# A change to a kernel

A Trainium2 kernel in raw Bass. Each change is traced through the code before it is run; then its result is given, and at the end why.

## The inputs

From the reference program:

~~~python
D_MODEL = 1024
BATCH = 1
SEQ = 256
DEPTH = 1
CTX_LEN = 256
GRID_W = 64
D_CONV = 1024
CONV_W = 3
N_Q_HEADS = 8
N_KV_HEADS = 2
HEAD_DIM = 128
GROUP = N_Q_HEADS // N_KV_HEADS
ROPE_THETA = 10000.0
D_FF = 2816
Q_BLOCK = 128
EPS = 1e-6
N_MOD = 9
Q_W = N_Q_HEADS * HEAD_DIM
KV_W = N_KV_HEADS * HEAD_DIM
PIECE_WIDTHS = (D_CONV, D_CONV, D_CONV, Q_W, KV_W, KV_W, 2 * D_MODEL)
D_IN = int(sum(PIECE_WIDTHS))
SPLITS = tuple(int(s) for s in np.cumsum(PIECE_WIDTHS)[:-1])
DEPTH_2 = 2
CHUNK = 64
A_HEADS = 4
A_WIDTH = D_MODEL
A_HEAD_DIM = A_WIDTH // A_HEADS
CONV_WIDTH = 4
B_HEADS = 8
B_WIDTH = D_MODEL
B_HEAD_DIM = B_WIDTH // B_HEADS
SB_BLOCK = 128
POOL_WINDOWS = (2, 4, 8, 16)
C_GROUPS = len(POOL_WINDOWS)
C_WIDTH = 2 * D_MODEL
C_GROUP_DIM = C_WIDTH // C_GROUPS
N_EVEN = (DEPTH_2 + 1) // 2
N_ODD = DEPTH_2 // 2
EVEN_SPLITS = [A_WIDTH] * 5 + [A_HEADS] * 2 + [B_WIDTH] * 4
EVEN_IN = sum(EVEN_SPLITS)
EVEN_OUT = A_WIDTH + B_WIDTH
ODD_IN = 2 * C_WIDTH
def setup_inputs(seed=0):
    out = dict(first_inputs(seed))
    for name, value in second_inputs(seed + 1).items():
        if name != "x":
            out[name + "_2"] = value
    return out
def setup_inputs(seed=0):
    import zlib
    import numpy as np
    out = dict(_drawn_inputs(seed))
    spreads = {}
    factors = {'q_norm_g': 8.0,
     'k_norm_g': 8.0,
     'post_norm_g_2': 2.909,
     'bias_i_2': 64.0,
     'head_norm_g_2': 4.2}
    for name, (base, spread) in spreads.items():
        noise = np.random.default_rng([zlib.crc32(name.encode()), seed]).standard_normal(out[name].shape)
        drawn = base * np.exp(spread * noise) if base else spread * noise
        out[name] = __import__('jax').numpy.asarray(drawn.astype(out[name].dtype))
    for name, factor in factors.items():
        out[name] = (out[name] * factor).astype(out[name].dtype)
    return out
~~~

## The kernel

This version passes the check below. Parts that the changes do not touch are left out, as marked.

~~~python
from contextlib import ExitStack
import numpy as np
import concourse.bass as bass
from concourse import mybir
F32 = mybir.dt.float32
F32R = mybir.dt.float32r
ALU = mybir.AluOpType
ACT = mybir.ActivationFunctionType
AX = mybir.AxisListType.X
D = 1024
T = 256
DFF = 2816
EPS = 1e-6
NEG = -1e30
WR = 6
SR = 4
LOOK = 3
NS = 6
LANES = 3
LAG = 2
VEC = {}
_at = 0
for _name, _n in (("n1", 8), ("n2", 8), ("n3", 8), ("fin", 8), ("pre0", 8), ("pre1", 8), ("post0", 8),
                  ("post1", 8), ("hn", 8), ("conv", 24), ("bmod", 72), ("cqk", 64), ("psc", 16),
                  ("qg", 1), ("kg", 1), ("c", 16), ("bi", 1), ("bf", 1)):
    VEC[_name] = (_at, _at + _n)
    _at += _n
NVEC = _at
# ... lines 29 to 35 stand in the diff
def constants():
    c = np.zeros((128, NCON), np.float32)
    def put(name, a):
        c[:, CON[name][0]:CON[name][0] + a.shape[1]] = a
# ... lines 40 to 43 left out
    perm = np.zeros((128, 128), np.float32)
    perm[swap, p] = 1.0
# ... lines 46 to 50 left out
    sel = np.zeros((128, 4, 128), np.float32)
# ... lines 52 to 56 left out
    row = (t // 64).astype(np.float32)[None, :] * inv[:, None]
    col = (t % 64).astype(np.float32)[None, :] * inv[:, None]
    put("cos", np.concatenate([np.cos(row), np.cos(row), np.cos(col), np.cos(col)], 0).astype(np.float32))
    put("sin", np.concatenate([-np.sin(row), np.sin(row), -np.sin(col), np.sin(col)], 0).astype(np.float32))
    cnt = []
# ... lines 62 to 67 stand in the diff
        self.sem, self.n, self.ops, self.seen = sem, 0, [], {}
    def wait(self, toks):
        for s, v in toks:
            if self.seen.get(id(s), 0) < v:
                self.seen[id(s)] = v
                self.ops.append(lambda e, s=s, v=v: e.wait_ge(s, v))
    def __call__(self, fn, *toks, mark=True):
        self.wait(toks)
        if not mark:
# ... lines 77 to 83 stand in the diff
    def play(self, e):
        for op in self.ops:
            op(e)
class Ring:
# ... lines 88 to 97 stand in the diff
        self.free[i] = list(toks)
class Act:
    def __init__(self, h, l):
        self.h, self.l, self.tok = h, l, [[] for _ in range(h.shape[1])]
def build_program(nc, w, out):
    with ExitStack() as ctx:
        def sem(name):
            return ctx.enter_context(nc.semaphore(name))
        def sbuf(st, name, shape, dt=F32):
            return st.enter_context(nc.sbuf_tensor(name, shape, dt))
        pe, act, dve, pool = (Queue(sem(f"s_{n}")) for n in ("pe", "act", "dve", "pool"))
        sp = Queue(None)
        s_w = [sem(f"s_w{i}") for i in range(WR)]
        s_in = [sem(f"s_in{i}") for i in range(6)]
        s_out = sem("s_out")
        V = sbuf(ctx, "V", [128, NVEC])
        C = sbuf(ctx, "C", [128, NCON])
# ... lines 115 to 120 left out
        TS = sbuf(ctx, "TS", [128, NS, 512])
        SQ = sbuf(ctx, "SQ", [128, 3, 512])
        RS = sbuf(ctx, "RS", [128, 2, 512])
        MOD = sbuf(ctx, "MOD", [128, 72, 2])
# ... lines 125 to 131 stand in the diff
        def con(name, a=0, b=None, rows=128):
            s, e = CON[name]
            return C[0:rows, s + a:(e if b is None else s + b)]
        fg = Ring([P[:, i, :] for i in range(4)])
        bg = Ring([P[:, i, :] for i in range(4, 7)])
        ts = Ring([TS[:, i, :] for i in range(NS)])
        sq = Ring([SQ[:, i, :] for i in range(3)])
        rs = Ring([RS[:, i, :] for i in range(2)])
        NB = P[:, 7, :]
        nb_free = [[]]
        def load(i, dst, src, q=act):
            q(lambda e: e.dma_start(dst, src).then_inc(s_in[i], 16), mark=False)
            return (s_in[i], 16)
        t_v = load(0, V[:, :], w["vecs"])
        t_c = load(1, C[:, :], w["consts"])
        t_x = load(2, X[:, :, 256:512], w["xt"].rearrange("(k p) t -> p k t", p=128))
        t_cx = load(3, X[:, :, 0:256], w["ctxt"].rearrange("(k p) t -> p k t", p=128))
        class Stream:
# ... lines 150 to 156 left out
            def pump(self):
                while self.loaded < len(self.specs) and (
# ... lines 159 to 163 left out
                    sp.wait(self.wfree.get(i - WR, []))
                    sp(lambda e, s=s, src=src, nk=nk, n=n: e.dma_start(W[:, s, 0:nk, 0:n], src)
                       .then_inc(s_w[s], 16), mark=False)
                    self.tok[i] = (s_w[s], 16 * (i // WR + 1))
                    self.loaded += 1
            def prep(self):
                self.pump()
                while (self.split < self.loaded and self.split < self.used + LOOK + 1):
                    i = self.split
                    src, nk, raw = self.specs[i]
# ... lines 174 to 186 stand in the diff
                    self.split += 1
                    self.pump()
            def take(self):
                self.prep()
                i = self.used
                self.used += 1
                assert i < self.split, "a chunk that isn't ready"
                if self.specs[i][2]:
                    return i, W[:, i % WR, 0:self.specs[i][1], :], None, [self.tok[i]]
                s, h, l, toks = self.slot[i]
                return i, h, l, toks
            def done(self, i, tok):
                if self.specs[i][2]:
                    self.wfree[i] = [tok]
                else:
                    self.hl.give(self.slot[i][0], tok)
                self.prep()
        st = Stream()
        prog = []
        back = []
        turn_at = [0]
        def tick():
            while back:
                i = turn_at[0] % min(LANES, len(back))
                try:
                    next(back[i])
                    turn_at[0] = i + 1
                    return
                except StopIteration:
                    back.pop(i)
                    turn_at[0] = i
# ... lines 218 to 220 left out
        def chunks_of(wt, r0, nk, c0, n=256, raw=False):
            out_ = []
            k = 0
            while k < nk:
                m = min(4, nk - k)
                src = wt[r0 + k * 128:r0 + (k + m) * 128, c0:c0 + n].rearrange("(t p) c -> p t c", p=128)
                out_.append((src, m, raw))
                k += m
            return out_
        def gemm(wt, r0, nk, c0, xa, cols, evict, transposed=True, x0=0):
            specs = chunks_of(wt, r0, nk, c0)
            a, b = cols
            def run():
                x = xa()
                ng = 2 if transposed else (b - a) // 128
                slots = [fg.take() for _ in range(ng)]
                k0 = 0
                for src, m, _ in specs:
                    i, h, l, toks = st.take()
                    pe.wait(toks)
                    for j in range(ng):
                        _, ps, free = slots[j]
                        pe.wait(free)
                        for k in range(m):
                            kk = k0 + k
                            pe.wait(x.tok[x0 + kk])
                            last = kk == nk - 1
                            if transposed:
                                o = ps[:, 0:b - a]
                                trip = [(h[:, k, j * 128:j * 128 + 128], x.h[:, x0 + kk, a:b]),
                                        (h[:, k, j * 128:j * 128 + 128], x.l[:, x0 + kk, a:b]),
                                        (l[:, k, j * 128:j * 128 + 128], x.h[:, x0 + kk, a:b])]
                            else:
                                o = ps[:, 0:256]
                                ta = a + j * 128
                                trip = [(x.h[:, x0 + kk, ta:ta + 128], h[:, k, :]),
                                        (x.h[:, x0 + kk, ta:ta + 128], l[:, k, :]),
# ... lines 258 to 264 stand in the diff
                            tok = t
                            give = evict(j, o, tok)
                            fg.give(slots[j][0], *give)
                    st.done(i, pe.now())
# ... lines 269 to 274 stand in the diff
            th = act(lambda e: e.activation(h, src, ACT.Copy), *toks)
            tl = dve(lambda e: e.tensor_tensor(l, src, h.bitcast(F32), ALU.subtract), th, *toks)
            return [th, tl]
        class Stats:
            def __init__(self, n, cols):
                self.n, self.i, self.cols = n, 0, cols
                self.o = NB[:, 0:cols]
                self.late = []
            def add(self, srcs, toks):
                s, q, free = sq.take()
                c = 0
                for src, scale in srcs:
                    d = q[:, c:c + src.shape[1]]
                    c += src.shape[1]
                    t = act(lambda e, d=d, src=src, scale=scale: e.activation(d, src, ACT.Square, scale=scale), *toks, *free)
                self.late.append((s, q[:, 0:self.cols], t))
                if len(self.late) > LAG:
                    self.sum()
            def sum(self):
                s, q, t = self.late.pop(0)
                f, g = self.i == 0, self.i == self.n - 1
                if f:
                    pe.wait(nb_free[0])
                self.t = pe(lambda e, o=self.o: e.matmul(o, con("one"), q, start=f, stop=g), t, t_c)
                sq.give(s, self.t)
                self.i += 1
            def finish(self):
# ... lines 302 to 317 stand in the diff
            t1 = dve(lambda e, tmp=tmp: e.scalar_tensor_tensor(tmp, xap, scale, r, ALU.mult, ALU.mult), rtok, *xtok, *tf)
            if shift is None:
                toks = split(tmp, h, l, t1, *free)
            else:
                th = act(lambda e, tmp=tmp: e.activation(h, tmp, ACT.Identity, bias=shift), t1, *free)
                tl = dve(lambda e, tmp=tmp: e.scalar_tensor_tensor(l, tmp, shift, h.bitcast(F32), ALU.add, ALU.subtract), th,
                         *free)
                toks = [th, tl]
# ... lines 326 to 374 stand in the diff
        x_tok = [[t_x, t_cx] for _ in range(8)]
        pe_mark = {"hx": []}
        def norm_mod(n, i, both):
            def run():
                a = 0 if both else 256
                stt = xs.pop("st", None)
                if stt is None:
                    stt = Stats(8, 512 - a)
                    for k in range(8):
                        stt.add([(X[:, k, a:512], 1.0)], x_tok[k])
                stt.finish()
                s, r, t, _ = stt.rstd(D)
                free = pe_mark["hx"]
                for k in range(8):
                    hx.tok[k] = []
                    for v, (ca, cb) in ((0, (256, 512)), (1, (0, 256)))[:2 if both else 1]:
# ... lines 391 to 397 stand in the diff
            a = 0 if both else 256
            nt = 512 - a
# ... lines 400 to 417 left out
            def ev_x(m0, f0):
                def evict(j, ps, tok):
# ... lines 420 to 426 stand in the diff
                    if f0 == 12:
                        square(k)
                    return toks
                return evict
            for f0, f1 in ((0, 12), (12, 22)):
                def mark():
                    hid_free[0] = [pe.now()]
                call(mark)
# ... lines 435 to 440 stand in the diff
                pe_mark["hx"] = [pe.now()]
            call(end)
        def square_of(a):
            def square(k):
                if k == 0:
                    xs["st"] = Stats(8, 512 - a)
                xs["st"].add([(X[:, k, a:512], 1.0)], x_tok[k])
            return square
        def square_twice(k):
# ... lines 450 to 459 stand in the diff
            def run():
                s = ExitStack()
                ph["st"] = s
# ... lines 463 to 477 stand in the diff
            s = ExitStack()
            ph["st"] = s
# ... lines 480 to 496 left out
        def ev_copy(dst, key, base=0):
            def evict(j, ps, tok):
                t = act(lambda e: e.activation(m[dst][:, base + j, 0:ps.shape[1]], ps, ACT.Copy), tok, *m["f"])
                m[key][base + j] = t
# ... lines 501 to 535 stand in the diff
            pts = {}
            def score(i):
                h, j = i // 2, i % 2
# ... lines 539 to 545 stand in the diff
                pi, p, pf = ts.take()
                t = act(lambda e: e.activation(p, ps, ACT.Exp, bias=sm[:, 1:2], scale=sc, accum_out=sm[:, 2:3]),
# ... lines 548 to 568 left out
            def gather(h):
# ... lines 570 to 573 left out
                for c in range(4):
                    tp = pe(lambda e, c=c: e.matmul(o, m["v"][:, c, kv * 128:kv * 128 + 128], pt[:, c, :],
                                                    start=c == 0, stop=c == 3), m["vt"][c], *toks, *bf)
                m["pring"].give(ri, tp)
                si, tmp, tf = ts.take()
                t = act(lambda e: e.activation(tmp[:, 0:T], o, ACT.Copy), tp, *tf)
# ... lines 580 to 592 stand in the diff
                turn(i)
                yield
# ... lines 595 to 607 stand in the diff
                ui, u, uf = m["uring"].take()
                t = act(lambda e: e.activation(u[:, 1:T + 1], ps, ACT.Copy), tok, *uf)
# ... lines 610 to 612 left out
        def ev_vc(base):
            def evict(j, ps, tok):
                k = base + j
                ui, u, t = cg.pop(k)
                tu = dve(lambda e: e.tensor_tensor(u[:, 1:T + 1], u[:, 1:T + 1], ps, ALU.mult), tok, t)
                si, y, sf = ts.take()
# ... lines 619 to 625 stand in the diff
                return [tu]
            return evict
# ... lines 628 to 674 left out
        call(drain)
# ... lines 676 to 694 left out
        def marks():
            pe_mark["hx"] = [pe.now()]
        call(marks)
        def ev_res(base):
# ... lines 699 to 705 stand in the diff
            return evict
# ... lines 707 to 714 stand in the diff
            stt = xs.pop("st")
            stt.finish()
# ... lines 717 to 732 stand in the diff
            rs.give(s1, x_tok[7][0])
            for k in range(8):
                hx.tok[k] = normed(X[:, k, 256:512], x_tok[k], r2, tb, vec("pre0", k), None,
# ... lines 736 to 738 left out
            def run():
                stt = Stats(8, T)
                for k in range(8):
                    stt.add([(X[:, k, 256:512], 1.0)], x_tok[k])
                stt.finish()
                s, r, t, _ = stt.rstd(D)
                for k in range(8):
                    hx.tok[k] = normed(X[:, k, 256:512], x_tok[k], r, t, vec(gain, k), None,
                                       XH[:, k, 256:512], XL[:, k, 256:512], *pe_mark["hx"])
                rs.give(s, *hx.tok[7])
# ... lines 749 to 751 left out
        WAB = w["w_in_ab_2"]
        def open_even():
# ... lines 754 to 763 left out
            for n in names:
                b = sbuf(s, f"E{n}", [128, 2, 2, T])
# ... lines 766 to 773 stand in the diff
            e["gz"] = dve(lambda en: en.memset(e["g"][:, :, :], 0.0), *f)
        call(open_even)
        def gate_rows():
            specs = []
# ... lines 778 to 780 left out
            def run():
                fi, ps, free = bg.take()
                fi2, ps2, free2 = bg.take()
                pe.wait(free + free2)
                for c in range(2):
                    i, a, _, toks = st.take()
                    pe.wait(toks)
                    for k in range(4):
                        kk = 4 * c + k
                        pe.wait(hx.tok[kk])
# ... lines 791 to 799 stand in the diff
                ig, lf, t2 = G[:, 0, 128:384], G[:, 1, 128:384], G[:, 2, 128:384]
                bi = V[0:4, VEC["bi"][0]:VEC["bi"][1]]
                bf = V[0:4, VEC["bf"][0]:VEC["bf"][1]]
                ti = dve(lambda en, ps=ps: en.tensor_scalar(ig, ps[0:4, 0:T], bi, None, ALU.add), t, e["gz"])
                tf = dve(lambda en: en.tensor_scalar(lf, ps2[0:4, 0:T], bf, None, ALU.add), t, e["gz"])
# ... lines 805 to 824 left out
                tm = dve(lambda en: en.tensor_tensor(G[:, 5, 128:384], G[:, 4, 128:384], G[:, 1, 128:384],
                                                     ALU.subtract), tn)
# ... lines 827 to 833 stand in the diff
                e["att"] = t
            prog.append((specs, run))
        gate_rows()
        def ev_conv(name, h):
            def evict(j, ps, tok):
                if j == 0:
                    e[name, h] = [*e["buf"][name].take(), []]
                _, b, free, toks = e[name, h]
                ch = (0 if name == "q" else 8) + 2 * h + j
                ci, u, cf = e["cr"].take()
                t0 = act(lambda en: en.activation(u[:, 3:T + 3], ps, ACT.Copy), tok, *cf)
                si, y, sf = ts.take()
# ... lines 846 to 852 stand in the diff
                ta = act(lambda en, y=y: en.activation(o, y, ACT.Tanh, scale=0.5), t, *free)
                t = dve(lambda en, y=y: en.scalar_tensor_tensor(o, o, 1.0, y, ALU.add, ALU.mult), ta)
                ts.give(si, t)
# ... lines 856 to 878 left out
        def mlstm(h):
# ... lines 880 to 891 left out
            t0 = dve(lambda en: en.tensor_tensor(wt[:, 0:128], p1[:, 0:128], con("nca"), ALU.add), tm, *wf)
            t1 = dve(lambda en: en.tensor_tensor(wt[:, 256:384], p1[:, 128:256], con("nca"), ALU.add), tm)
# ... lines 894 to 920 left out
            pe.wait(f4 + vt)
# ... lines 922 to 933 left out
            t = dve(lambda en, dn=dn: en.tensor_tensor(dn, dn, ex[:, 0, :], ALU.max), t, td)
            e["br"].give(ei, t)
            t = dve(lambda en, dn=dn: en.reciprocal(dn, dn), t)
# ... lines 937 to 943 stand in the diff
            e["br"].give(di, ta)
            tok = [dve(lambda en, j=j: en.scalar_tensor_tensor(hh[:, j, :], og[:, j, :], 1.0, hh[:, j, :],
                                                               ALU.add, ALU.mult), tok[j], *ot) for j in range(2)]
            e["buf"]["o"].give(oi, *tok)
            yield
# ... lines 949 to 956 stand in the diff
            ri, r, t3, t1 = Stats(1, T).rstd(256, p5[:, 0:T], tp)
# ... lines 958 to 964 stand in the diff
                e["y"].tok[c] = split(hh[:, j, :], e["y"].h[:, c, :], e["y"].l[:, c, :], t, *e["f"])
            rs.give(ri, t)
# ... lines 967 to 969 left out
        def stick(g):
# ... lines 971 to 1001 left out
            for j, (b, p, li, ln, wi, zz, t, tp, wf) in enumerate(heads):
# ... lines 1003 to 1014 left out
                b3, p3, f3 = bg.take()
                pe(lambda en, p3=p3, zz=zz, j=j: en.matmul(p3[:, 0:T], v[:, 0, j * 128:j * 128 + 128], zz[:, 0:T],
                                                           start=True, stop=False), t, *vt, *f3, mark=False)
                tn = pe(lambda en, p3=p3, zz=zz, j=j: en.matmul(p3[:, 128:256], v[:, 1, j * 128:j * 128 + 128],
                                                                zz[:, T:384], start=False, stop=True))
# ... lines 1020 to 1026 stand in the diff
                e["y"].tok[c] = split(tmp, e["y"].h[:, c, :], e["y"].l[:, c, :], t, *e["f"])
                ts.give(si, *e["y"].tok[c])
                yield
# ... lines 1030 to 1032 left out
        for h in range(4):
# ... lines 1034 to 1038 left out
            call(drain)
            call(lambda h=h: back.append(mlstm(h)))
        for g in range(4, 8):
# ... lines 1042 to 1046 left out
            call(drain)
            call(lambda g=g: back.append(stick(g)))
        call(drain)
# ... lines 1050 to 1116 left out
                t1 = dve(lambda en, y=y, cur=cur: en.tensor_tensor(y[:, 0:n], cv[:, cur, 16:16 + n], con("cnt", off, off + n),
                                                     ALU.mult), t, *sf)
# ... lines 1119 to 1169 left out
        def store():
# ... lines 1171 to 1173 left out
            sp.wait([(s_out, 16 * 8)])
        call(store)
        for specs, _ in prog:
            st.specs += specs
        for _, run in prog:
# ... lines 1179 to 1196 left out
    def put(name, x):
        s, e = VEC[name]
        v[:, s:e] = np.asarray(x).reshape(e - s, 128).T
# ... lines 1200 to 1232 left out
    aps = {n: nc.dram_tensor(f"in_{n}", a.shape, mybir.dt.from_np(a.dtype), kind="ExternalInput").ap()
           for n, a in arrays.items()}
# ... lines 1235 to 1238 left out
~~~

## The check

Each version is built for the chip and then run in the instruction-level simulator with its race detector on. The run must end, and the outputs must be finite and agree with the reference within bounds. A version can fail by a data race, a semaphore race, a deadlock, NaN or inf, wrong values, a read of memory that it has not written, or a refusal by the build. The simulator fills memory that was never written with NaN and refuses most reads of bytes that still belong to an earlier tile.

## Change 1, to the kernel above

~~~diff
--- before.py
+++ after.py
@@ -29,7 +29,8 @@
 CON = {}
 _at = 0
 for _name, _n in (("id", 128), ("one", 128), ("perm", 128), ("tri", 128), ("m01", 128), ("nst", 128),
-                  ("nca", 128), ("sel", 512), ("cos", 256), ("sin", 256), ("cnt", 60)):
+                  ("nca", 128), ("sel", 512), ("cos", 256), ("sin", 256), ("cnt", 26), ("eps", 1),
+                  ("hot", 16)):
     CON[_name] = (_at, _at + _n)
     _at += _n
 NCON = _at
@@ -62,6 +63,11 @@
     for w in (2, 4, 8, 16):
         cnt += [1.0 / (i + 1) for i in range(w - 1)]
     put("cnt", np.tile(np.array(cnt, np.float32)[None, :], (128, 1)))
+    put("eps", np.full((128, 1), EPS, np.float32))
+    hot = np.zeros((128, 4, 4), np.float32)
+    for i in range(4):
+        hot[:, i, i] = 1.0
+    put("hot", hot.reshape(128, 16))
     return c
 class Queue:
     def __init__(self, sem):
@@ -77,7 +83,7 @@
             self.ops.append(fn)
             return None
         self.n += 1
-        self.ops.append(lambda e, fn=fn, s=self.sem: fn(e).then_inc(s, 1))
+        self.ops.append(lambda e, s=self.sem: fn(e).then_inc(s, 1))
         return (self.sem, self.n)
     def now(self):
         return (self.sem, self.n)
@@ -88,10 +94,10 @@
     def __init__(self, aps, free=()):
         self.aps, self.n, self.free = aps, 0, [list(free) for _ in aps]
     def take(self):
-        i = self.n % len(self.aps)
-        self.n += 1
+        n = len(self.aps)
+        i = next((self.n + j) % n for j in range(n) if self.free[(self.n + j) % n] is not None)
+        self.n = i + 1
         free = self.free[i]
-        assert free is not None, "the slot is still held"
         self.free[i] = None
         return i, self.aps[i], free
     def give(self, i, *toks):
@@ -125,7 +131,7 @@
         AM = sbuf(ctx, "AM", [128, 3, 2, 8])
         GM = sbuf(ctx, "GM", [128, 2, 2, 8])
         SC = sbuf(ctx, "SC", [128, 16])
-        ROW = sbuf(ctx, "ROW", [2, 2, 256])
+        AC0 = sbuf(ctx, "AC0", [128, 4, 256])
         P = ctx.enter_context(nc.psum_tensor("P", [128, 8, 512], F32))
         def vec(name, i=0, n=1):
             return V[:, VEC[name][0] + i:VEC[name][0] + i + n]
@@ -174,13 +180,13 @@
                     if raw:
                         self.split += 1
                         continue
-                    if self.hl.free[self.hl.n % SR] is None:
+                    if all(f is None for f in self.hl.free):
                         break
                     s, _, free = self.hl.take()
                     a = W[:, i % WR, 0:nk, :]
                     h, l = WH[:, s, 0:nk, :], WL[:, s, 0:nk, :]
                     th = act(lambda e, h=h, a=a: e.activation(h, a, ACT.Copy), self.tok[i], *free)
-                    tl = dve(lambda e, h=h, l=l, a=a: e.tensor_tensor(l, a, h.bitcast(F32), ALU.subtract),
+                    tl = dve(lambda e, l=l, a=a, h=h: e.tensor_tensor(l, a, h.bitcast(F32), ALU.subtract),
                              self.tok[i], th, *free)
                     self.wfree[i] = [th, tl]
                     self.slot[i] = (s, h, l, [th, tl])
@@ -258,7 +264,7 @@
                                         (x.l[:, x0 + kk, ta:ta + 128], h[:, k, :])]
                             for n, (s_, m_) in enumerate(trip):
                                 fin = last and n == 2
-                                t = pe(lambda e, o=o, s_=s_, m_=m_, f=(kk == 0 and n == 0), g=fin:
+                                t = pe(lambda e, f=(kk == 0 and n == 0), g=fin, o=o, s_=s_, m_=m_:
                                        e.matmul(o, s_, m_, start=f, stop=g),
                                        mark=fin or (n == 2 and k == m - 1 and j == ng - 1))
                         if last:
@@ -269,6 +275,7 @@
                     k0 += m
                     tick()
             prog.append((specs, run))
+            more(2 if nk > 8 else 1)
         def call(fn):
             prog.append(([], fn))
         def split(src, h, l, *toks):
@@ -302,16 +309,17 @@
                 while self.late:
                     self.sum()
             def rstd(self, dim, src=None, t=None):
-                src, t = (self.o, self.t) if src is None else (src, t)
+                own = src is None
+                if own:
+                    src, t = self.o, self.t
                 n = src.shape[1]
                 s, r, free = rs.take()
                 r = r[:, 0:n]
-                t1 = dve(lambda e, r=r, src=src: e.tensor_scalar(r, src, 1.0 / dim, EPS, ALU.mult, ALU.add), t, *free)
-                if src is self.o:
-                    nb_free[0] = [t1]
-                t2 = act(lambda e, r=r: e.activation(r, r, ACT.Sqrt), t1)
+                t2 = act(lambda e, r=r, src=src: e.activation(r, src, ACT.Sqrt, scale=1.0 / dim, bias=con("eps")), t, t_c, *free)
+                if own:
+                    nb_free[0] = [t2]
                 t3 = dve(lambda e, r=r: e.reciprocal(r, r), t2)
-                return s, r, t3, t1
+                return s, r, t3, t2
         def normed(xap, xtok, r, rtok, scale, shift, h, l, *free):
             s, tmp, tf = ts.take()
             tmp = tmp[:, 0:xap.shape[1]]
@@ -326,49 +334,107 @@
             ts.give(s, *toks)
             return toks
         tsc = act(lambda e: e.activation(SC[:, :], vec("c", 0, 16), ACT.Silu), t_v)
-        row = Ring([ROW[:, i, :] for i in range(2)])
         mod_tok = {}
-        def mods(g):
-            specs = chunks_of(w["w_mod"], 0, 8, g * 256, raw=True)
+        acc_free = [[], []]
+        mod_todo = []
+        def mod_src(g, k):
+            src = w["w_mod"][k * 128:k * 128 + 128, g * 1024:g * 1024 + 1024]
+            return [(src.rearrange("p (t c) -> p t c", c=256), 4, True)]
+        def mods_first(g):
+            specs = [x for k in range(8) for x in mod_src(g, k)]
             def run():
-                fi, ps, free = bg.take()
-                pe.wait([tsc, t_c] + free)
-                for c in range(2):
+                two = [bg.take() for _ in range(2)]
+                pe.wait([tsc, t_c] + two[0][2] + two[1][2])
+                for k in range(8):
                     i, a, _, toks = st.take()
                     pe.wait(toks)
-                    for k in range(4):
-                        kk = 4 * c + k
-                        t = pe(lambda e, a=a, k=k, kk=kk: e.matmul(ps[0:2, 0:256], SC[:, 2 * kk:2 * kk + 2],
-                                                                   a[:, k, :], start=kk == 0, stop=kk == 7),
-                               mark=k == 3)
+                    for n in range(2):
+                        t = pe(lambda e, a=a, k=k, n=n: e.matmul(two[n][1][0:2, :], SC[:, 2 * k:2 * k + 2],
+                                                                 a[:, 2 * n:2 * n + 2, :], start=k == 0, stop=k == 7),
+                               mark=n == 1)
                     st.done(i, t)
-                ri, r, rf = row.take()
-                t = dve(lambda e: e.tensor_copy(r, ps[0:2, 0:256]), t, *rf)
-                for m in range(2):
-                    tm = pe(lambda e, m=m: e.matmul(ps[:, 256 + 2 * m:258 + 2 * m], r[:, m * 128:m * 128 + 128],
-                                                    con("id", 0, 2, 2), start=True, stop=True), t)
-                row.give(ri, tm)
-                for m in range(2):
-                    j = 2 * g + m
-                    tv = dve(lambda e, m=m, j=j: e.tensor_scalar(
-                        MOD[:, j, :], ps[:, 256 + 2 * m:258 + 2 * m], vec("bmod", j), None, ALU.add), tm, t_v)
-                    mod_tok[j] = tv
-                bg.give(fi, tv)
+                rows = [ts.take() for _ in range(2)]
+                tc = []
+                for n in range(2):
+                    tc.append(dve(lambda e, n=n: e.tensor_copy(rows[n][1][0:2, :], two[n][1][0:2, :]), t, *rows[n][2]))
+                ps = two[0][1]
+                for j in range(8):
+                    t = pe(lambda e, j=j: e.matmul(ps[:, 2 * j:2 * j + 2],
+                                              rows[j // 4][1][0:2, (j % 4) * 128:(j % 4) * 128 + 128],
+                                              con("id", 0, 2, 2), start=True, stop=True), *tc)
+                for n in range(2):
+                    ts.give(rows[n][0], t)
+                mod_out(g, ps, (0, 1), t)
+                for n in range(2):
+                    bg.give(two[n][0], mod_tok[g])
             prog.append((specs, run))
+        def mod_out(g, ps, vs, t):
+            for v in vs:
+                t = dve(lambda e, v=v: e.tensor_tensor(
+                    MOD[:, 8 * g:8 * g + 8, v], ps[:, v:v + 15:2], vec("bmod", 8 * g, 8), ALU.add), t, t_v)
+            mod_tok[g] = t
+        def mod_part(g, k, vs):
+            specs = mod_src(g, k)
+            def run():
+                if k == 0:
+                    while mod_todo:
+                        tick()
+                i, a, _, toks = st.take()
+                for v in vs:
+                    acc = ACC[v]()
+                    c = SC[:, 2 * k + v:2 * k + v + 1]
+                    if k == 0:
+                        t = dve(lambda e, acc=acc, c=c: e.tensor_scalar(acc, a, c, None, ALU.mult), *toks, tsc, *acc_free[v])
+                    else:
+                        t = dve(lambda e, acc=acc, c=c: e.scalar_tensor_tensor(acc, a, c, acc, ALU.mult, ALU.add), *toks,
+                                acc_free[v])
+                    acc_free[v] = t if k < 7 else [t]
+                st.done(i, t)
+                if k == 7:
+                    mod_todo.append(g)
+                    back.insert(0, mod_sum(g, vs))
+            prog.append((specs, run))
+        def mod_sum(g, vs):
+            yield
+            yield
+            bi, ps, bf = bg.take()
+            for v in vs:
+                acc = ACC[v]()
+                for j in range(8):
+                    t = pe(lambda e, acc=acc, j=j, v=v: e.matmul(
+                        ps[:, 2 * j + v:2 * j + v + 1], acc[:, j // 2, (j % 2) * 128:(j % 2) * 128 + 128],
+                        con("one", 0, 1), start=True, stop=True), *acc_free[v], *bf)
+                acc_free[v] = [t]
+            mod_out(g, ps, vs, t)
+            bg.give(bi, mod_tok[g])
+            mod_todo.remove(g)
+        mod_plan = []
+        def mod_list(gs):
+            for g in gs:
+                for k in range(8):
+                    mod_plan.append((g, k, (0, 1) if g < 5 else (0,)))
+        def more(n):
+            for _ in range(n):
+                if mod_plan:
+                    mod_part(*mod_plan.pop(0))
+        def need(*gs):
+            for g in gs:
+                while g not in mod_tok:
+                    tick()
         def mod(i, k, v):
             return MOD[:, 8 * i + k, v:v + 1]
         def scales(n, name, i):
             for v in range(2):
                 t = dve(lambda e, v=v: e.scalar_tensor_tensor(
                     AM[:, n, v, :], MOD[:, 8 * i:8 * i + 8, v], 1.0, vec(name, 0, 8), ALU.add, ALU.mult),
-                    mod_tok[8 * i + 7])
+                    mod_tok[i])
             am_tok[n] = t
         am_tok = {}
         gm_tok = {}
         def gates(n, i):
             for v in range(2):
                 t = dve(lambda e, v=v: e.tensor_scalar(
-                    GM[:, n, v, :], MOD[:, 8 * i:8 * i + 8, v], 0.5, None, ALU.mult), mod_tok[8 * i + 7])
+                    GM[:, n, v, :], MOD[:, 8 * i:8 * i + 8, v], 0.5, None, ALU.mult), mod_tok[i])
             gm_tok[n] = t
         hx = Act(XH, XL)
         xs = {}
@@ -391,7 +457,7 @@
                         hx.tok[k] += normed(X[:, k, ca:cb], x_tok[k], r[:, ca - a:cb - a], t,
                                             AM[:, n, v, k:k + 1], mod(i, k, v),
                                             XH[:, k, ca:cb], XL[:, k, ca:cb],
-                                            am_tok[n], mod_tok[8 * i + 7], *free)
+                                            am_tok[n], mod_tok[i], *free)
                 rs.give(s, *hx.tok[7])
             return run
         def ffn(win, wout, n, both, hid, square):
@@ -420,7 +486,7 @@
                     k = m0 + j
                     toks = []
                     for v, (ca, cb) in ((0, (256, 512)), (1, (0, 256)))[:2 if both else 1]:
-                        toks.append(dve(lambda e, ca=ca, cb=cb, v=v: e.scalar_tensor_tensor(
+                        toks.append(dve(lambda e, v=v, ca=ca, cb=cb: e.scalar_tensor_tensor(
                             X[:, k, ca:cb], ps[:, ca - a:cb - a], GM[:, n, v, k:k + 1], X[:, k, ca:cb],
                             ALU.mult, ALU.add), tok, gm_tok[n], *x_tok[k]))
                     x_tok[k] = toks
@@ -435,6 +501,8 @@
                 for f in range(f0, f1, 2):
                     gemm(win, 0, 8, f * 128, lambda: hx, (a, 512), ev_a(f))
                     gemm(win, 0, 8, DFF + f * 128, lambda: hx, (a, 512), ev_b(f, f0))
+                if f0 == 0:
+                    call(lambda: (need(2 + 6 * n), gates(n, 2 + 6 * n)))
                 for m in range(0, 8, 2):
                     gemm(wout, f0 * 128, f1 - f0, m * 128, hid, (0, nt), ev_x(m, f0))
             def end():
@@ -450,10 +518,11 @@
             if k == 0:
                 xs["st"] = Stats(8, 512)
             xs["st"].add([(X[:, k, 256:512], 1.0), (X[:, k, 256:512], vec("fin", k))], x_tok[k])
+        ACC = [lambda: AC0[:, :, :], lambda: ph["acc"][:, :, :]]
         now = lambda: [q.now() for q in (pe, act, dve) if q.n]
-        for g in range(12):
-            mods(g)
-        call(lambda: (scales(0, "n1", 1), gates(0, 2)))
+        mods_first(0)
+        mods_first(1)
+        call(lambda: scales(0, "n1", 1))
         call(norm_mod(0, 0, True))
         ph = {}
         def open_ffn(tag, n):
@@ -463,15 +532,16 @@
                 h = sbuf(s, f"GH{tag}", [128, 12, n], F32R)
                 l = sbuf(s, f"GL{tag}", [128, 12, n], F32R)
                 ph["hid"] = Act(h, l)
+                if n == 512:
+                    ph["acc"] = sbuf(s, "AC1", [128, 4, 256])
             return run
         def close():
             ph["st"].close()
         call(open_ffn(1, 512))
+        mod_list([2, 3, 4, 5])
         ffn(w["ffn1_w_in"], w["ffn1_w_out"], 0, True, lambda: ph["hid"], square_of(0))
         call(close)
-        for g in range(12, 36):
-            mods(g)
-        call(lambda: (scales(1, "n2", 4), scales(2, "n3", 7), gates(1, 8)))
+        call(lambda: (need(3, 4), scales(1, "n2", 4)))
         call(norm_mod(1, 3, True))
         m = {}
         def open_mix():
@@ -501,35 +571,51 @@
                 return [t]
             return evict
         WIN = w["w_in"]
-        gemm(WIN, 0, 8, 4096, lambda: hx, (0, 512), ev_copy("k", "kt"))
-        gemm(WIN, 0, 8, 4352, lambda: hx, (0, 512), ev_copy("v", "vt"), transposed=False)
-        for i in range(4):
-            gemm(WIN, 0, 8, 3072 + 256 * i, lambda: hx, (256, 512), ev_copy("q", "qt", 2 * i))
-        def qk_norm(dst, key, h, n, gain, lat):
-            ap = m[dst][:, h, 0:n]
-            s, q, free = sq.take()
-            q = q[:, 0:n]
-            t = act(lambda e, q=q: e.activation(q, ap, ACT.Square), m[key][h], *free)
+        def qk_norm(heads):
+            bi, ps, bf = bg.take()
+            for i, (key, ap, gain, rot, res) in enumerate(heads):
+                s, q, free = sq.take()
+                q = q[:, 0:T]
+                t = act(lambda e, q=q, ap=ap: e.activation(q, ap, ACT.Square), m["raw"][key], *free)
+                tp = pe(lambda e, q=q, ps=ps, i=i: e.matmul(ps[0:4, 0:T], con("hot", 4 * i, 4 * i + 4), q, start=i == 0,
+                                                stop=i == 3), t, *bf)
+                sq.give(s, tp)
+            ri, r, rf = rs.take()
+            r = r[0:4, 0:T]
+            t = act(lambda e, r=r, ps=ps: e.activation(r, ps[0:4, 0:T], ACT.Sqrt, scale=1.0 / 128, bias=con("eps", rows=4)), tp,
+                    *rf)
+            bg.give(bi, t)
+            tr = dve(lambda e, r=r: e.reciprocal(r, r), t)
             yield
-            bi, ps, bf = bg.take()
-            tp = pe(lambda e, q=q, ps=ps: e.matmul(ps[:, 0:n], con("one"), q, start=True, stop=True), t, *bf)
-            sq.give(s, tp)
-            ri, r, t3, t1 = Stats(1, n).rstd(128, ps[:, 0:n], tp)
-            bg.give(bi, t1)
-            t = dve(lambda e: e.scalar_tensor_tensor(ap, ap, gain, r, ALU.mult, ALU.mult), t3)
-            rs.give(ri, t)
-            x = ap[:, lat:lat + T]
-            yield
-            bi, ps, bf = bg.take()
-            tp = pe(lambda e, ps=ps: e.matmul(ps[:, 0:T], con("perm"), x, start=True, stop=True), t, *bf)
-            si, tmp, tf = ts.take()
-            tmp = tmp[:, 0:T]
-            ta = dve(lambda e, tmp=tmp, ps=ps: e.tensor_tensor(tmp, ps[:, 0:T], con("sin"), ALU.mult), tp, *tf)
-            bg.give(bi, ta)
-            tb = dve(lambda e: e.tensor_tensor(x, x, con("cos"), ALU.mult), tp)
-            tc = dve(lambda e, tmp=tmp: e.tensor_tensor(x, x, tmp, ALU.add), ta, tb)
-            ts.give(si, tc)
-            m["ready"][key, h] = tc
+            todo = []
+            def turned(ap, res, t):
+                bi, ps, bf = bg.take()
+                tp = pe(lambda e: e.matmul(ps[:, 0:T], con("perm"), ap, start=True, stop=True), t, *bf)
+                si, tmp, tf = ts.take()
+                tmp = tmp[:, 0:T]
+                ta = dve(lambda e, tmp=tmp: e.tensor_tensor(tmp, ps[:, 0:T], con("sin"), ALU.mult), tp, *tf)
+                bg.give(bi, ta)
+                tb = dve(lambda e: e.tensor_tensor(ap, ap, con("cos"), ALU.mult), tp)
+                tc = dve(lambda e, tmp=tmp: e.tensor_tensor(ap, ap, tmp, ALU.add), ta, tb)
+                ts.give(si, tc)
+                m["ready"][res] = tc
+            for i, (key, ap, gain, rot, res) in enumerate(heads):
+                bi, ps, bf = bg.take()
+                tp = pe(lambda e, r=r, ps=ps, i=i: e.matmul(ps[:, 0:T], con("sel", 128 * i, 128 * i + 128, 4), r, start=True,
+                                                stop=True), tr, *bf)
+                t = dve(lambda e, ap=ap, gain=gain, ps=ps: e.scalar_tensor_tensor(ap, ap, gain, ps[:, 0:T], ALU.mult, ALU.mult), tp)
+                bg.give(bi, t)
+                if i == 3:
+                    rs.give(ri, tp)
+                if todo:
+                    turned(*todo.pop())
+                if rot:
+                    todo.append((ap, res, t))
+                else:
+                    m["ready"][res] = t
+                yield
+            if todo:
+                turned(*todo.pop())
         def attention():
             sc = float(128) ** -0.5
             held = {}
@@ -539,7 +625,8 @@
                 kv = h // 4
                 bi, ps, bf = bg.take()
                 tp = pe(lambda e: e.matmul(ps, m["q"][:, h, j * 128:j * 128 + 128], m["k"][:, kv, :],
-                                           start=True, stop=True), m["ready"]["qt", h], m["ready"]["kt", kv], *bf)
+                                           start=True, stop=True), m["ready"]["q", h], m["ready"]["k", kv, 0],
+                        m["ready"]["k", kv, T], *bf)
                 si, sm, sf = m["sring"].take()
                 t = dve(lambda e: e.tensor_reduce(sm[:, 0:1], ps, AX, ALU.max), tp, *sf)
                 t = dve(lambda e: e.tensor_scalar(sm[:, 1:2], sm[:, 0:1], -sc, None, ALU.mult), t)
@@ -580,13 +667,17 @@
                 bg.give(bi, t)
                 m["o"].tok[h] = split(tmp[:, 0:T], m["o"].h[:, h, :], m["o"].l[:, h, :], t, *m["f"])
                 ts.give(si, *m["o"].tok[h])
-            while ("qt", 0) not in m["ready"] or ("kt", 0) not in m["ready"]:
+            def missing(i):
+                h = i // 2
+                return not (("q", h) in m["ready"] and ("k", h // 4, 0) in m["ready"]
+                            and ("k", h // 4, T) in m["ready"])
+            while missing(0):
                 yield
             score(0)
             yield
             for i in range(16):
                 if i + 1 < 16:
-                    while ("qt", (i + 1) // 2) not in m["ready"] or ("kt", (i + 1) // 8) not in m["ready"]:
+                    while missing(i + 1):
                         yield
                     score(i + 1)
                 yield
@@ -595,13 +686,26 @@
                 if i % 2:
                     gather(i // 2)
                     yield
+        def start_k():
+            m["raw"] = {("k", h): m["kt"][h] for h in range(2)}
+            back.append(qk_norm([(("k", h), m["k"][:, h, c:c + T], vec("kg"), c > 0, ("k", h, c))
+                                 for h in range(2) for c in (0, T)]))
+        def start_q(n):
+            for h in range(4 * n, 4 * n + 4):
+                m["raw"]["q", h] = m["qt"][h]
+            back.append(qk_norm([(("q", h), m["q"][:, h, :], vec("qg"), True, ("q", h))
+                                 for h in range(4 * n, 4 * n + 4)]))
         def start_attention():
-            for h in range(2):
-                back.append(qk_norm("k", "kt", h, 512, vec("kg"), 256))
-            for h in range(8):
-                back.append(qk_norm("q", "qt", h, 256, vec("qg"), 0))
             back.append(attention())
+        gemm(WIN, 0, 8, 4096, lambda: hx, (0, 512), ev_copy("k", "kt"))
+        gemm(WIN, 0, 8, 4352, lambda: hx, (0, 512), ev_copy("v", "vt"), transposed=False)
+        call(start_k)
+        for i in range(4):
+            gemm(WIN, 0, 8, 3072 + 256 * i, lambda: hx, (256, 512), ev_copy("q", "qt", 2 * i))
+            if i % 2:
+                call(lambda i=i: start_q(i // 2))
         call(start_attention)
+        mod_list([6, 7])
         cg = {}
         def ev_cg(base):
             def evict(j, ps, tok):
@@ -619,7 +723,7 @@
                 y = y[:, 0:T]
                 t = dve(lambda e, y=y: e.tensor_scalar(y, u[:, 0:T], vec("conv", k), None, ALU.mult), tu, *sf)
                 for c in (1, 2):
-                    t = dve(lambda e, c=c, y=y: e.scalar_tensor_tensor(y, u[:, c:c + T], vec("conv", 8 * c + k), y,
+                    t = dve(lambda e, y=y, c=c: e.scalar_tensor_tensor(y, u[:, c:c + T], vec("conv", 8 * c + k), y,
                                                                   ALU.mult, ALU.add), t)
                 m["uring"].give(ui, t)
                 cg[k] = (si, y, t)
@@ -699,7 +803,7 @@
             def evict(j, ps, tok):
                 k = base + j
                 t = dve(lambda e: e.scalar_tensor_tensor(X[:, k, 256:512], ps, mod(5, k, 0), X[:, k, 256:512],
-                                                         ALU.mult, ALU.add), tok, mod_tok[47], *x_tok[k])
+                                                         ALU.mult, ALU.add), tok, mod_tok[5], *x_tok[k])
                 x_tok[k] = [t]
                 square_of(256)(k)
                 return [t]
@@ -707,8 +811,10 @@
         for i in range(4):
             gemm(w["w_out"], 0, 8, 256 * i, lambda: m["o2"], (0, T), ev_res(2 * i))
         call(close)
+        call(lambda: (need(6, 7), scales(2, "n3", 7)))
         call(norm_mod(2, 6, False))
         call(open_ffn(2, 256))
+        mod_list([8])
         ffn(w["ffn2_w_in"], w["ffn2_w_out"], 1, False, lambda: ph["hid"], square_twice)
         call(close)
         def two_norms():
@@ -717,16 +823,14 @@
             s1, r1, f1 = rs.take()
             s2, r2, f2 = rs.take()
             r1, r2 = r1[:, 0:T], r2[:, 0:T]
-            t = dve(lambda e, r1=r1: e.tensor_scalar(r1, NB[:, 0:T], 1.0 / D, EPS, ALU.mult, ALU.add), stt.t, *f1)
-            t = act(lambda e, r1=r1: e.activation(r1, r1, ACT.Sqrt), t)
+            t = act(lambda e, r1=r1: e.activation(r1, NB[:, 0:T], ACT.Sqrt, scale=1.0 / D, bias=con("eps")), stt.t, *f1)
             ta = dve(lambda e, r1=r1: e.reciprocal(r1, r1), t)
             t = dve(lambda e, r2=r2, r1=r1: e.tensor_tensor(r2, r1, r1, ALU.mult), ta, *f2)
             t = dve(lambda e, r2=r2: e.scalar_tensor_tensor(r2, NB[:, T:2 * T], 1.0 / D, r2, ALU.mult, ALU.mult), t)
             nb_free[0] = [t]
-            t = dve(lambda e, r2=r2: e.tensor_scalar(r2, r2, EPS, None, ALU.add), t)
-            t = act(lambda e, r2=r2: e.activation(r2, r2, ACT.Sqrt), t)
+            t = act(lambda e, r2=r2: e.activation(r2, r2, ACT.Sqrt, bias=con("eps")), t)
             for k in range(8):
-                x_tok[k] = [dve(lambda e, k=k, r1=r1: e.scalar_tensor_tensor(
+                x_tok[k] = [dve(lambda e, r1=r1, k=k: e.scalar_tensor_tensor(
                     X[:, k, 256:512], X[:, k, 256:512], vec("fin", k), r1, ALU.mult, ALU.mult), ta)]
                 if k == 1:
                     tb = dve(lambda e, r2=r2: e.reciprocal(r2, r2), t)
@@ -766,8 +870,8 @@
                 e["buf"][n] = Ring([b[:, i, :, :] for i in range(2)], f)
             b = sbuf(s, "EW", [128, 2, 384])
             e["wr"] = Ring([b[:, i, :] for i in range(2)], f)
-            b = sbuf(s, "ES", [128, 2, 384])
-            e["sr"] = Ring([b[:, i, :] for i in range(2)], f)
+            b = AC0[:, :, :].rearrange("p a b -> p (a b)")
+            e["sr"] = Ring([b[:, 384 * i:384 * i + 384] for i in range(2)], f)
             e["br"] = Ring([X[:, 2 * i:2 * i + 2, 0:256] for i in range(4)], f)
             t = dve(lambda en: en.memset(e["cv"][:, :, :], 0.0), *f)
             e["cr"] = Ring([e["cv"][:, i, :] for i in range(2)], [t])
@@ -791,9 +895,9 @@
                         for hf, src in ((0, XH), (1, XL)):
                             f, g = kk == 0 and hf == 0, kk == 7 and hf == 1
                             xx = src[:, kk, 256:512].bitcast(F32)
-                            pe(lambda en, a=a, k=k, f=f, g=g, xx=xx, ps=ps: en.matmul(
+                            pe(lambda en, xx=xx, ps=ps, a=a, f=f, g=g, k=k: en.matmul(
                                 ps[0:4, 0:T], a[:, k, 0:4], xx, start=f, stop=g), mark=False)
-                            t = pe(lambda en, a=a, k=k, f=f, g=g, xx=xx: en.matmul(
+                            t = pe(lambda en, xx=xx, a=a, f=f, g=g, k=k: en.matmul(
                                 ps2[0:4, 0:T], a[:, k, 4:8], xx, start=f, stop=g), mark=True)
                     st.done(i, t)
                 G = e["g"]
@@ -827,7 +931,7 @@
                 e["rows"] = tm
                 fi, ps, free = bg.take()
                 for j in range(2):
-                    t = pe(lambda en, j=j, ps=ps: en.transpose(ps[:, 4 * j:4 * j + 4], G[:, 2, 128 + 128 * j:256 + 128 * j],
+                    t = pe(lambda en, ps=ps, j=j: en.transpose(ps[:, 4 * j:4 * j + 4], G[:, 2, 128 + 128 * j:256 + 128 * j],
                                                         con("id", 0, 4, 4)), tz, *free)
                 t = dve(lambda en, ps=ps: en.tensor_copy(e["at"][:, :, :], ps[:, 0:8].rearrange("p (j h) -> p j h", j=2)), t)
                 bg.give(fi, t)
@@ -846,7 +950,7 @@
                 y = y[:, 0:T]
                 t = dve(lambda en, y=y: en.tensor_scalar(y, u[:, 0:T], vec("cqk", ch), None, ALU.mult), t0, *sf)
                 for c in (1, 2, 3):
-                    t = dve(lambda en, c=c, y=y: en.scalar_tensor_tensor(y, u[:, c:c + T], vec("cqk", 16 * c + ch), y,
+                    t = dve(lambda en, y=y, c=c: en.scalar_tensor_tensor(y, u[:, c:c + T], vec("cqk", 16 * c + ch), y,
                                                                     ALU.mult, ALU.add), t)
                 e["cr"].give(ci, t)
                 o = b[:, j, :]
@@ -937,7 +1041,7 @@
             hi, hh, hf = e["br"].take()
             tok = []
             for j in range(2):
-                ta = dve(lambda en, j=j, dn=dn: en.scalar_tensor_tensor(hh[:, j, :], p4[:, j * T:j * T + T], 0.5, dn,
+                ta = dve(lambda en, dn=dn, j=j: en.scalar_tensor_tensor(hh[:, j, :], p4[:, j * T:j * T + T], 0.5, dn,
                                                                  ALU.mult, ALU.mult), tn, t, *hf)
                 tok.append(ta)
             bg.give(b4, ta)
@@ -949,8 +1053,8 @@
             b5, p5, f5 = bg.take()
             for j in range(2):
                 s, sqq, sf = sq.take()
-                t = act(lambda en, j=j, sqq=sqq: en.activation(sqq[:, 0:T], hh[:, j, :], ACT.Square), tok[j], *sf)
-                tp = pe(lambda en, j=j, sqq=sqq: en.matmul(p5[:, 0:T], con("one"), sqq[:, 0:T], start=j == 0,
+                t = act(lambda en, sqq=sqq, j=j: en.activation(sqq[:, 0:T], hh[:, j, :], ACT.Square), tok[j], *sf)
+                tp = pe(lambda en, sqq=sqq, j=j: en.matmul(p5[:, 0:T], con("one"), sqq[:, 0:T], start=j == 0,
                                                            stop=j == 1), t, *f5)
                 sq.give(s, tp)
             yield
@@ -958,7 +1062,7 @@
             bg.give(b5, t1)
             for j in range(2):
                 c = 2 * h + j
-                t = dve(lambda en, j=j, c=c: en.scalar_tensor_tensor(hh[:, j, :], hh[:, j, :], vec("hn", c), r,
+                t = dve(lambda en, c=c, j=j: en.scalar_tensor_tensor(hh[:, j, :], hh[:, j, :], vec("hn", c), r,
                                                                      ALU.mult, ALU.mult), t3)
                 t = dve(lambda en, j=j: en.scalar_tensor_tensor(hh[:, j, :], hh[:, j, :], 0.5, zg[:, j, :],
                                                                 ALU.mult, ALU.mult), t, *zt)
@@ -1020,7 +1124,7 @@
                 e["wr"].give(wi, tn)
                 si, tmp, sf = ts.take()
                 tmp = tmp[:, 0:T]
-                t = dve(lambda en, p3=p3, tmp=tmp, j=j: en.scalar_tensor_tensor(tmp, p3[:, 0:T], 0.5, zg[:, j, :],
+                t = dve(lambda en, tmp=tmp, p3=p3, j=j: en.scalar_tensor_tensor(tmp, p3[:, 0:T], 0.5, zg[:, j, :],
                                                                                 ALU.mult, ALU.mult), tn, *zt, *sf)
                 bg.give(b3, t)
                 c = 8 + 2 * g - 8 + j
~~~

### Trace

1. Hunks in order.
 - CON: `cnt` 60→26 columns, new `eps` (1) and `hot` (16).
 - Queue and other lambdas: default arguments reordered.
 - `Ring.take`: searches for any free slot.
 - `ROW` replaced by `AC0` [128,4,256].
 - `Stream.prep`: break only when all slots are held.
 - `gemm`: calls `more`.
 - `rstd` and `two_norms`: Sqrt reads PSUM directly with scale and an `eps` bias.
 - `mods` replaced by `mods_first`, `mod_part`, `mod_sum`, `mod_out`, `need`; `mod_tok` is keyed by group of eight.
 - `ffn`: `need` and `gates` inside.
 - `open_ffn`: `AC1`.
 - `qk_norm`: four heads per generator, through `hot` and `sel`.
 - `attention`: new ready keys.
 - Even phase: `sr` lives in `AC0`.

2. Constants. The loop appends 1+3+7+15 = 26 values, so `("cnt", 26)` fits exactly. `hot` is 4×4 = 16 columns. `eps` is a [128,1] bias pointer, legal for ScalarE. The first `rstd` waits `t_c` on the act queue, which covers later act reads.

3. Space. Old ROW was 2·256·4 = 2048 B per partition; AC0 is 4096 B. In ffn1, the printed tensors plus the ones inferable from their indexing come to about 143 KB, and GH/GL (49152) and AC1 (4096) bring that to about 196 KB, below 208 KiB. The mix total cannot be formed from the printed lines. The even phase loses ES (3072 B).

4. `Ring.take`. Does the search run out of slots? `rs` has two. `start_k` is followed by two q gemms of two chunks each, so four ticks: the k generator has run its prologue and heads 0–2 and still holds one rs slot. `start_q(0)` follows, and the next tick has `turn_at` 1, so q0 takes the second slot. The next tick runs k's head 3, where `rs.give(ri, tp)` frees the first. Two more ticks finish k. Then `start_q(1)` takes the freed slot. Holders never exceed two. Each bg slot in `qk_norm` is given before its `yield`.

5. `rstd`. ACT now reads the PSUM source, and the returned fourth token is `t2`, the ACT read. `bg.give(b5, t1)` and `nb_free[0] = [t2]` therefore wait for the right reader. In `two_norms` the DVE read of NB waits `ta`, which waits the ACT read, so the two engines do not meet in that bank.

6. `mods_first(0)`, `(1)`. Banks `two[0]` and `two[1]` each accumulate k = 0..7 with start at k=0. The copies wait `t`, the last PE token. The eight transposing matmuls write `ps[:, 2j:2j+2]` after both copies (`*tc`). They use start each time, which by the Trainium skill's PSUM page clears bits over the bank but not data, so earlier columns survive. `ps[:, v:v+15:2]` has eight elements (0..14 or 1..15). `mod_tok[0]` and `[1]` are set, both v written.

7. `mod_part` trips. k=0 waits `mod_todo` empty and `*acc_free[v]`, the last PE read. k=1..6 chain on one token. k=7 stores `[t]`, which `mod_sum` waits through `*acc_free[v]`. The sum over partitions uses the `one` column and writes column 2j+v. `mod_out` then writes `MOD[:, 8g:8g+8, v]` for `v in vs`.

8. Schedule of parts. ffn1 offers 12+8+10+8 = 38 places for 32 parts. Group 2 completes within the first 12 gemms, so `need(2)` finds its generator. Group 4 is parts 17–24, inside ffn1, so `ph["acc"]` is live when used. Group 8 has 12 gemms for eight parts before `need(8)`. Groups 6 and 7 need 16 places; the 3×1024 convolution columns and 2048 gate columns with w_out, at 256 per gemm, would give at least 20, though most of those calls are left out.

9. `qk_norm` values. `hot` slice i puts the square sum of head i in row i and adds zero to the others; start at i=0, stop at 3. `sel` rows 0..3 broadcast row i (its fill is left out, its shape agrees). Keys `("k",h,0)`, `("k",h,T)` and `("q",h)` are written by the non-rotated or `turned` branches, and `missing` tests all three.

10. `AC0` as `sr`: 2·384 = 768 of 1024 columns. Its last mod use is group 8's PE read, issued before `gates(1, 8)`, long before `open_even`; the line defining its free tokens `f` is left out.

11. Who writes MOD column v=1 for each group? `mod_list` gives `(0, 1) if g < 5 else (0,)`. So groups 5..8 pass `vs = (0,)`, and `mod_out` writes only `MOD[:, 8g:8g+8, 0]`. Readers: `mod(5, k, 0)` and `norm_mod(2, 6, False)` take v=0. But `scales` keeps `for v in range(2)`, reading `MOD[:, 8 * i:8 * i + 8, v]`.

12. Run `scales(2, "n3", 7)`: v=0 reads `MOD[:, 56:64, 0]`, written by group 7. v=1 reads `MOD[:, 56:64, 1]`. The removed `mods` wrote both columns with `MOD[:, j, :]` for all 72 j; the new code never writes this one. No printed memset of MOD exists, and MOD is allocated once in the outer context. The instruction reads unwritten bytes. `gates(1, 8)` repeats it with `MOD[:, 64:72, 1]`.

13. Does it reach the output? AM[:,2,1] and GM[:,1,1] are consumed only when `both` is true; for n=2 and ffn2 it is false. The final values would be untouched, but the read itself happens on every schedule, and the filled NaN enters AM.

14. Weighing. Ring, bank and token orders close on printed lines. The certain fault is the DVE read of `MOD[:, 56:64, 1]` in `scales(2, "n3", 7)`, met before `gates(1, 8)`. A read of never-written memory is forecast, with NaN on the way as the other face of the same event; a pass remains possible only if dead values are tolerated.

Verdict before the run: it reads memory that it has not written, or goes out of bounds (chance of passing: 17 in 100).

### Result

The version read memory that it had not written, or went out of bounds.

~~~text
RuntimeError: Attempt to read data for sbuf tensor MOD (id: 17) accessed memory that's uninitialized
~~~

## Trying a fix

Steps 11 and 12 found this fault: the uninitialized `MOD` of the message is the v=1 column of groups 7 and 8, read by `scales(2, "n3", 7)` and `gates(1, 8)`. A repair must bound both reader loops by the `g < 5` rule of `mod_list`.

~~~diff
--- before.py
+++ after.py
@@ -425,5 +425,5 @@
             return MOD[:, 8 * i + k, v:v + 1]
         def scales(n, name, i):
-            for v in range(2):
+            for v in range(2 if i < 5 else 1):
                 t = dve(lambda e, v=v: e.scalar_tensor_tensor(
                     AM[:, n, v, :], MOD[:, 8 * i:8 * i + 8, v], 1.0, vec(name, 0, 8), ALU.add, ALU.mult),
@@ -433,5 +433,5 @@
         gm_tok = {}
         def gates(n, i):
-            for v in range(2):
+            for v in range(2 if i < 5 else 1):
                 t = dve(lambda e, v=v: e.tensor_scalar(
                     GM[:, n, v, :], MOD[:, 8 * i:8 * i + 8, v], 0.5, None, ALU.mult), mod_tok[i])
~~~

Groups 1, 2 and 4 keep both columns; groups 7 and 8 now read only column 0, which `mod_out` writes. The skipped `AM[:, 2, 1, :]` and `GM[:, 1, 1, :]` have no reader, since both consumers run with `both` false. Tokens stay defined, and no space is added. The remaining risk is a fault that the stop hid in ffn2, `two_norms` or the even phase, where `sr` lies in `AC0` behind left-out tokens; the printed orders there look closed. Chance of passing: 83 in 100.

The patched version passed the check.

The run confirms that bounding both loops lets the whole check pass, though the patched version was not run on a chip. The patch cures the fault: it removes the unused arithmetic on column 1, adds no wait, and gives up no part of the change. The two loops were mended together, so no run shows either hunk alone. The message names only `MOD`; in the order of the DVE queue the read that stopped the run is that of `scales(2, "n3", 7)`, and `gates(1, 8)` would have come after it. The word "must" in the try is too strict: a memset of `MOD` ordered before its first writes would also leave no byte of it unwritten, though it would keep the dead arithmetic (not run). The forecast's closed orders in the even phase partly guess at left-out token lines.

## Why change 1 failed

The deciding rule, that a VectorE read of unwritten bytes is refused even when its result is dead, comes from the stated check and the message. Before the change, `mods` wrote `MOD[:, j, :]`, both columns, for all 72 `j`, and that protected the loops.

By the code a chip would compute unused values in `AM[:, 2, 1, :]` and `GM[:, 1, 1, :]`, so only the checker objects (not run on a chip).

The trace in hindsight. The forecast before the first run was right, and by the real cause. Recounts hold: 26 `cnt` values, 12+8+10+8 = 38 places for 32 parts, 768 of 1024 columns of `AC0`.

Step 13 has one false phrase: "the filled NaN enters AM". The run stopped with a RuntimeError at the read of `MOD`, so that instruction stored nothing. Step 1 is also wrong about `Queue`: its lambda's defaults were not reordered, but `fn=fn` was dropped, which is harmless because each `__call__` has its own `fn`. Its line on `two_norms` fits only the first Sqrt there; the second reads `r2` in SBUF, with the `eps` bias and no scale. In step 8, `need(2)` finds `mod_tok[2]` already set and no waiting generator, because part 9 ticks until `mod_todo` is empty; the conclusion stands.

Steps 3, 8, 9 and 10 rested partly on left-out lines. So step 14 says too much with "Ring, bank and token orders close on printed lines": step 10 itself names a left-out line for the free tokens of `AC0`. The pass of the patched version settles, for the simulator, the doubts on `Ring.take`, the `sel` fill, the mix space and the `AC0` free tokens.

To carry over. When a change stops producing some columns of a table because their final use is dead, check every intermediate loop that still reads the whole table, even if its result is never used.
